# A change to a kernel

A Trainium2 kernel in raw Bass. Each change is traced through the code before it is run; then its result is given, and at the end why.

## The inputs

From the reference program:

~~~python
D_MODEL = 1024
BATCH = 1
SEQ = 256
DEPTH = 2
CTX_LEN = 256
GRID_W = 64
N_MIXERS = 2
N_LAYERS_A = (DEPTH + 1) // 2
N_LAYERS_B = DEPTH // 2
BRANCH_WIDTH = D_MODEL
DA_HEAD_DIM = 64
DA_HEADS = BRANCH_WIDTH // (2 * DA_HEAD_DIM)
DA_QK_WIDTH = DA_HEADS * 2 * DA_HEAD_DIM
DA_IN_WIDTH = 2 * DA_QK_WIDTH + 2 * BRANCH_WIDTH
GQ_HEAD_DIM = 128
GQ_HEADS = BRANCH_WIDTH // GQ_HEAD_DIM
GQ_KV_HEADS = 2
GQ_Q_WIDTH = GQ_HEADS * GQ_HEAD_DIM
GQ_KV_WIDTH = GQ_KV_HEADS * GQ_HEAD_DIM
GQ_IN_WIDTH = GQ_Q_WIDTH + 2 * GQ_KV_WIDTH + BRANCH_WIDTH
ROPE_THETA = 10000.0
Q_BLOCK = 128
NORM_EPS = 1e-6
DEPTH_2 = 1
CHUNK = 64
HEAD_DIM = 64
MIX_WIDTH = D_MODEL
A_WIDTH = MIX_WIDTH // 2
B_WIDTH = MIX_WIDTH - A_WIDTH
A_HEADS = A_WIDTH // HEAD_DIM
B_HEADS = B_WIDTH // HEAD_DIM
KV_LATENT = 128
IDX_HEADS = 4
IDX_DIM = 32
TOPK_MAX = 256
NUM_BUCKETS = 32
MAX_DISTANCE = 128
ROPE_BASE = 10000.0
RMS_EPS = 1e-6
GN_EPS = 1e-5
IN_WIDTH = sum(IN_SIZES)
_drawn_inputs = setup_inputs
def setup_inputs(seed=0):
    out = dict(first_inputs(seed))
    for name, value in second_inputs(seed + 1).items():
        if name != "x":
            out[name + "_2"] = value
    return out
def setup_inputs(seed=0):
    import zlib
    import numpy as np
    out = dict(_drawn_inputs(seed))
    spreads = {}
    factors = {'b_qk_g': 3.729,
     'q_norm_w_2': 8.0,
     'k_norm_w_2': 8.0,
     'kv_norm_w_2': 8.0,
     'rel_bias_2': 14.674,
     'ret_gn_w_2': 103.063,
     'ret_gn_b_2': 93.225,
     'norm2_w_2': 13.773}
    for name, (base, spread) in spreads.items():
        noise = np.random.default_rng([zlib.crc32(name.encode()), seed]).standard_normal(out[name].shape)
        drawn = base * np.exp(spread * noise) if base else spread * noise
        out[name] = __import__('jax').numpy.asarray(drawn.astype(out[name].dtype))
    for name, factor in factors.items():
        out[name] = (out[name] * factor).astype(out[name].dtype)
    return out
~~~

## The kernel

This version passes the check below. Parts that the changes do not touch are left out, as marked.

~~~python
import math
from contextlib import ExitStack
import concourse.bass as bass
from concourse import mybir
F32 = mybir.dt.float32
F32R = mybir.dt.float32r
ALU = mybir.AluOpType
ACTF = mybir.ActivationFunctionType
AX_X = mybir.AxisListType.X
P = 128
D = 1024
KT = D // P
XT = 2
NT = 4
COLS = 512
HALF_KT = 4
RING = 3
RAW = 6
HEADS = 8
# ... lines 20 to 29 left out
C_SILU, C_PRE, C_ADAB, C_KV, C_SUB, N_COLS = 0, 16, 32, 80, 81, 82
FIRST, SECOND = range(HALF_KT), range(HALF_KT, KT)
class Sequence:
    def __init__(self, moved):
        self.moved, self.count, self.last = moved, {}, None
    def note(self, ins, sem):
        self.count[sem.name] = self.count.get(sem.name, 0) + 1
        self.last = (sem, self.count[sem.name])
    def freed(self, ins, name):
        self.last = self.moved(name)
# ... lines 40 to 48 left out
def loads_plan():
    def both(stage, c):
        return [(stage, c, h) for h in range(2)]
    plan = []
    for c in range(8):
        plan += both("in0", c)
        for t in range(NT):
            if (c, t) in BESIDE_IN0:
# ... lines 57 to 62 stand in the diff
            if stage == "in1" and c < 2:
                plan += both("ada1", 4 + c)
    for j in range(FFN_STEPS):
        plan += [("gu", j, 0), ("gu", j, 1)]
        if j > 0:
            plan.append(("down", j - 1, 0))
    plan.append(("down", FFN_STEPS - 1, 0))
    return plan
GEMM_CHUNKS = {"ada0": 4, "in0": 8, "ada0g": 2, "ada1": 6, "out0": 2, "in1": 5, "out1": 2, "in2": 6, "out2": 2}
def sparse_keys(t):
    return (t + 1) * P
def gemm_tiles(stage, chunk):
    if stage.startswith("ada"):
        return [0]
    if stage == "out0":
# ... lines 78 to 83 left out
STEPS0 = [(n // HEADS + XT * light, n % HEADS) for n in range(XT * HEADS) for light in range(2)]
TILES0 = [0, 2, 1, 3]
FEATURE_TILES = {"turn_o0": TILES0, "turn_o1": [0, 1], "turn_o2": [0, 1], "norm2": [0, 1], "norm3": [0, 1]}
BY_TILE = [(0, 0), (1, 0), (0, 1), (1, 1)]
# ... lines 88 to 93 stand in the diff
RESTS_BESIDE1 = {5: 0, 6: 1, 7: 0, 9: 1, 10: 0, 13: 1, 15: 0}
GATED_BESIDE1 = {4: (3, 0), 8: (3, 1), 11: (4, 0), 15: (4, 1)}
def banks_plan():
    order = {b: [] for b in range(8)}
    place = {}
    def put(name, bank):
        place[name] = (bank, len(order[bank]))
        order[bank].append(name)
# ... lines 102 to 109 left out
    def norm(stage, ks=range(KT)):
        for k in ks:
            put((stage, k), 2 + k % 4)
    def to_feature(stage, tiles):
        for n, t in enumerate(tiles):
# ... lines 115 to 121 left out
    for i, (s, n) in enumerate([(0, 0), (0, 1), (1, 0), (1, 1), (0, 2), (1, 2), (0, 3), (1, 3)]):
# ... lines 123 to 162 left out
    for pair in range(HALF_KT):
# ... lines 164 to 221 left out
    for j in range(FFN_STEPS):
        for t in range(XT):
            put(("gu", j, t), 4 + (t if j > 1 else j))
            put(("turn_h", j, t), 6 + t)
    return place
# ... lines 227 to 233 stand in the diff
    with ctx:
        def sb(name, shape, dt=F32):
            return ctx.enter_context(nc.sbuf_tensor(name, shape, dt))
        def sem(name):
            return ctx.enter_context(nc.semaphore(name))
        with ExitStack() as parts:
            rest_k = parts.enter_context(nc.sbuf_tensor("rest_k", [P, HEADS, NT * P], F32R))
            act_hi = parts.enter_context(nc.sbuf_tensor("act_hi", [P, KT, NT * P], F32R))
            act_lo = parts.enter_context(nc.sbuf_tensor("act_lo", [P, KT, NT * P], F32R))
            w_lo = parts.enter_context(nc.sbuf_tensor("w_lo", [P, RAW, 2048], F32R))
            parts.enter_context(nc.sbuf_tensor("w_hi_place", [P, RING, 2048], F32R))
            round_q = parts.enter_context(nc.sbuf_tensor("round_q", [P, HEADS, NT * P], F32R))
            round_k = parts.enter_context(nc.sbuf_tensor("round_k", [P, HEADS, NT * P], F32R))
            round_v = parts.enter_context(nc.sbuf_tensor("round_v", [P, NT, D], F32R))
            rest_q = parts.enter_context(nc.sbuf_tensor("rest_q", [P, NT * HEADS, P], F32R))
# ... lines 249 to 251 left out
        raw = sb("raw", [P, RAW, 2048])
# ... lines 253 to 320 left out
        psum = ctx.enter_context(nc.psum_tensor("psum", [P, 8, COLS], F32))
        toep_dram = nc.dram_tensor("toep_scratch", (HEADS, COLS), F32, kind="Internal").ap()
        landed = [sem(f"raw_landed{i}") for i in range(RAW)]
# ... lines 324 to 326 left out
        full = [sem(f"bank{b}_full") for b in range(8)]
# ... lines 328 to 354 left out
        s_qc, s_qx, s_again = sem("context_features_rounded"), sem("x_features_rounded"), sem("x_and_ctx_again")
        s_rot0, s_rest0 = sem("x_features_rotated"), sem("x_features_rest")
        s_idle, s_blockhi, s_blocklo = sem("idle_operands_ready"), sem("first_blocks_rounded"), sem("first_blocks_rest")
        s_hi0, s_f0, s_lo0 = sem("first_hi_ready"), sem("first_features_copied"), sem("first_lo_ready")
# ... lines 359 to 364 stand in the diff
            return gate0[:, s, c * COLS:(c + 1) * COLS]
        def mod_rows(l, c):
            if l == 0:
                return mrow[:, c * COLS:(c + 1) * COLS]
# ... lines 369 to 375 left out
        ss_post = {("out0", t): 12 + 2 * t for t in range(NT)}
        ss_post.update({("out1", t): 20 + 2 * t for t in range(XT)})
        ss_lat, ss_ka = 24, 26
        def half_src(stage, c, h):
            rows = slice(h * HALF_KT * P, (h + 1) * HALF_KT * P)
            def cut(w, lo, n):
                return w[rows, lo:lo + n].rearrange("(k p) n -> p k n", p=P)
            if stage == "ada0g":
# ... lines 384 to 390 left out
            if stage in ("out0", "out1"):
# ... lines 392 to 401 left out
        def half_size(key):
            stage, c, _ = key
            return HALF_KT * IN2[c][1] if stage == "in2" else 2048
        def half_width(key):
            stage, c, _ = key
            return IN2[c][1] if stage == "in2" else D if stage == "down" else COLS
        def as_blocks(g, buf, at):
            key = halves[g]
# ... lines 410 to 422 left out
        def split_parts(g):
            key = halves[g]
            at, size = load_no[key] % RAW, half_size(key)
            if key not in ASIDE:
                return [(w_hi[:, slots[g], 0:size], raw[:, at, 0:size], w_lo[:, at, 0:size])]
            parts = []
            for i, buf in enumerate((act_hi, act_lo)):
                r = slice(i * 1024, (i + 1) * 1024)
                parts.append((buf[:, HALF_KT:KT, XT * P:], raw[:, at, r].rearrange("p (k n) -> p k n", k=HALF_KT),
                              w_lo[:, at, r].rearrange("p (k n) -> p k n", k=HALF_KT)))
            return parts
        def raw_view(n):
            return raw[:, n % RAW, 0:half_size(loads[n])].rearrange("p (k n) -> p k n", n=half_width(loads[n]))
        ada0_bufs = [buf.rearrange("p (q k n) -> p q k n", q=2, k=HALF_KT)[:, q]
                     for buf in (act_hi_f32[:], kT[:].rearrange("p h n -> p (h n)"),
# ... lines 438 to 441 left out
        for g, (stage, c, h) in enumerate(halves):
# ... lines 443 to 445 left out
            elif h == 0:
                firsts += 1
                released[g] = (s_wused, firsts)
            else:
                key = (stage, c, 1) if stage == "gu" else (stage, c, gemm_tiles(stage, c)[-1])
                b, n = place[key]
                released[g] = (full[b], n + 1)
        slots, slot_free, last_in, in_ring = [], [], {}, 0
        for g, key in enumerate(halves):
            slots.append(RING if key in ASIDE else in_ring % RING)
            in_ring += key not in ASIDE
            last = last_in.get(slots[g])
            b, n = place[("in1", 2, NT - 1)]
            slot_free.append(released[last] if last is not None else (full[b], n + 1) if key in ASIDE else None)
# ... lines 460 to 470 stand in the diff
            elif h == 0:
                firsts += 1
                emptied[n] = (s_adaused, firsts)
            else:
                b, at = place[(stage, c, 0)]
                emptied[n] = (full[b], at + 1)
# ... lines 477 to 479 left out
        for key, width in ([(("norm0", t), 1) for t in range(NT)]
# ... lines 481 to 487 left out
                           + [(("gn", t), 8) for t in range(XT)] + [(("norm3", t), 1) for t in range(XT)]):
            pow_at[key] = (len(pows), n, width)
            pows.append((n, width))
            n += width
# ... lines 492 to 497 stand in the diff
            def load(dst, src, s):
                sp.dma_start(dst, src).then_inc(s, 16)
            def stream(n):
                if n >= RAW:
                    sp.wait_ge(*emptied[n - RAW])
                dst = raw_view(n)
                parts = half_src(*loads[n])
                if len(parts) == 1:
                    sp.dma_start(dst, parts[0]).then_inc(landed[n % RAW], 16)
                else:
                    for i, part in enumerate(parts):
                        sp.dma_start(dst[:, :, i * FFN_COLS:(i + 1) * FFN_COLS], part).then_inc(landed[n % RAW], 16)
            def modulation(c):
                for h in range(2):
# ... lines 512 to 517 stand in the diff
            modulation(0)
            stream(0)
            for t in range(XT):
                load(xs[:, XT + t, :], a["ctx"][0, t * P:(t + 1) * P, :], s_ctxin)
# ... lines 522 to 525 left out
            for n in range(2, RAW):
                stream(n)
            for n in range(RAW, len(loads)):
                if loads[n] == ("ada1", 1, 0):
                    b, at = place[("ada0", 1, 0)]
# ... lines 531 to 536 stand in the diff
                    for t in range(NT):
                        src = a["x"] if t < XT else a["ctx"]
                        load(xs[:, t, :], src[0, (t % XT) * P:(t % XT + 1) * P, :], s_again)
                    load(k_flat[:, 0:D], a["ada_b"][0, 2 * D:3 * D].partition_broadcast(P), s_par1)
# ... lines 541 to 543 left out
                if loads[n] == ("out1", 0, 0):
                    sp.wait_ge(s_res, NT)
                    load(gain2, a["norm1_w_2"][0].partition_broadcast(P), s_gain2)
                if loads[n] == ("gu", 0, 0):
                    b, at = place[("ret_s", HEADS - 1)]
                    sp.wait_ge(full[b], at + 1)
                    load(gain3, a["norm2_w_2"][0].partition_broadcast(P), s_gain3)
                if loads[n] == ("in2", 0, 0):
                    b, at = place[("pv1", XT * HEADS - 1)]
                    sp.wait_ge(full[b], at + 1)
                    load(onehot, a["k_onehot"], s_onehot)
                if loads[n] == ("in2", 3, 0):
                    b, at = place[("bias",)]
                    sp.wait_ge(free[b], at + 1)
                    sp.dma_start(toep_dram, toep).then_inc(s_toepw, 16)
                if loads[n] == ("in2", 5, 0):
                    sp.wait_ge(s_xn, xn_base["norm2"] + XT)
                    load(decay, a["k_decay"], s_par2)
                    sp.wait_ge(s_toepw, 16)
# ... lines 563 to 568 left out
            for t in range(XT):
                for c in range(2):
                    r = slice(c * COLS, (c + 1) * COLS)
                    sp.wait_ge(s_outr, 2 * t + c + 1)
                    sp.dma_start(out[0, t * P:(t + 1) * P, r], xs[:, t, r]).then_inc(s_store, 16)
            sp.wait_ge(s_store, 32 * XT)
        def bank_full(name):
            return full[place[name][0]]
        def bank_free(name):
            return free[place[name][0]]
        def finished(name):
            b, n = place[name]
            return full[b], n + 1
# ... lines 582 to 584 left out
        def tile_cols(t, n=1):
            return slice(t * P, (t + n) * P)
        def features1(stage, k):
            return sc[:, 4 + k % 4, 0:XT * P] if stage == "norm1" else v_flat[:, 2048 + XT * P * (k % 4):2048 + XT * P * (k % 4 + 1)]
# ... lines 589 to 599 stand in the diff
            n = 2 * (2 * c + s)
            return [round_q[:, n + i, :] for i in range(2)]
        def query_rstd(p):
            t, h = divmod(p, HEADS)
            n0 = pow_at[("qk1", h // 4, t)][1] + h % 4
            return rstd[:, n0:n0 + 1]
        def queries1(h, t):
            return [round_q[:, h, tile_cols(XT * rest + t)] for rest in range(2)]
        def keys1(h, cols1):
            return [round_k[:, h, cols1], round_v[:, h, COLS + cols1.start:COLS + cols1.stop]]
        def turned1(c, t):
            if c < 2:
                return [b for b in queries1(slice(4 * c, 4 * c + 4), t)] + [float(P) ** -0.5]
            return keys1(slice(0, 2), tile_cols(t)) + [1.0]
# ... lines 614 to 621 left out
        for stage, count in (("turn_o0", 8), ("norm1", 8), ("norm1c", 8), ("turn_o1", 4), ("norm2", 4),
                             ("turn_o2", 4), ("norm3", 4), ("hidden", 2 * FFN_STEPS)):
# ... lines 624 to 626 left out
        act_of = {"in0": "norm0", "out0": "turn_o0", "in1": "norm1", "out1": "turn_o1", "in2": "norm2",
# ... lines 628 to 644 left out
        def _(pe):
            def begin(name):
                b, n = place[name]
                if n:
                    pe.wait_ge(free[b], n)
                return psum[:, b, :]
            def act_ready(stage, c, t, k):
                src = act_of[stage]
# ... lines 653 to 659 left out
                elif src in act_base:
                    if t == 0:
                        pe.wait_ge(s_act, act_base[src] + k + 1)
                elif k % HALF_KT == 0:
                    pe.wait_ge(*moved((src, t, k // HALF_KT)))
            def gemm_unit(stage, c, t, ks=range(KT)):
# ... lines 666 to 669 left out
                for k in ks:
# ... lines 671 to 675 left out
                    hi, lo = hi_block(g0 + h, kk), lo_block(g0 + h, kk)
                    if stage == "in0" and c in BY_FEATURES:
# ... lines 678 to 682 left out
                        elif k == KT - 1:
                            mm.then_inc(bank_full(name), 1)
# ... lines 685 to 691 left out
                    if k == HALF_KT - 1 and t == (gemm_tiles(stage, c)[-1] if stage != "gu" else XT - 1):
# ... lines 693 to 713 left out
            def mod_columns(l, c):
                rows = mod_rows(l, c)
# ... lines 716 to 722 left out
            def gate_row(l, s, c):
# ... lines 724 to 731 left out
                hi, lo = gate_parts(s, c)
                pe.matmul(o, ones[:], hi, start=True, stop=False)
                pe.matmul(o, ones[:], lo, start=False, stop=True).then_inc(bank_full(name), 1)
            def norm(stage, ks=range(KT)):
# ... lines 736 to 749 left out
                for k in ks:
# ... lines 751 to 753 left out
                    mm.then_inc(bank_full((stage, k)), 1)
            def norm_tile(stage, t):
                pe.wait_ge(s_xn, xn_base[stage] + t + 1)
                for h in range(2):
# ... lines 758 to 761 left out
                    mm.then_inc(bank_full((stage, t, h)), 1)
            def to_feature(stage, tiles, src, parts=(0, 1)):
                for t in tiles:
                    pe.wait_ge(s_tok, tok_base[stage] + feature_no(stage, t) + 1)
                    for h in parts:
# ... lines 767 to 771 left out
                        mm.then_inc(bank_full((stage, t, h)), 1)
            def turn(name, blocks=4):
# ... lines 774 to 777 left out
                mm.then_inc(bank_full(name), 1)
            def turn_probs(name, src, blocks):
# ... lines 780 to 782 left out
                mm.then_inc(bank_full(name), 1)
# ... lines 784 to 791 left out
            pe.transpose(o[:, 0:16], vecs[0:16, :], ident[0:16, 0:16]).then_inc(bank_full(("silu",)), 1)
            stay_awake(1, 6)
            pe.wait_ge(s_cst, 1)
            def norm0_part(n, s):
# ... lines 796 to 801 left out
                mm.then_inc(bank_full(name), 1)
# ... lines 803 to 807 left out
            pe.transpose(o[:, 0:N_COLS], vecs[0:N_COLS, :], ident[0:N_COLS, 0:N_COLS]).then_inc(bank_full(("cols",)), 1)
# ... lines 809 to 832 left out
                        gemm_unit("in0", 0, t, ks=range(2 * n, 2 * n + 2))
            for t in range(XT):
                gemm_unit("in0", 0, t, ks=range(6, KT))
            def scores0(p):
# ... lines 837 to 851 stand in the diff
                    gemm_unit("in0", c, t, ks=range(KT) if c else range(6, KT))
                if (c, t) in BESIDE_IN0:
                    for h in range(2):
                        ada_half(*BESIDE_IN0[(c, t)], h)
                if (c, t) in COLUMNS_IN0:
                    mod_columns(1, COLUMNS_IN0[(c, t)])
                if (c, t) == (5, 2):
                    pe.wait_ge(s_rest0, len(units0))
                    scores0(0)
                    scores0(1)
            def values0(p):
                t, h = STEPS0[p]
                blocks = NT if t < XT else XT
                pe.wait_ge(*moved(("t0", p)))
                o = begin(("pv0", p))
# ... lines 867 to 870 left out
                mm.then_inc(bank_full(("pv0", p)), 1)
            for p in range(NT * HEADS):
                pe.wait_ge(s_comb, p + 1)
                turn_probs(("t0", p), sc[:, 4 + p % 2, :], XT if STEPS0[p][0] >= XT else NT)
# ... lines 875 to 921 left out
            def scores1(p):
# ... lines 923 to 928 left out
                pe.matmul(o, q_lo, k_hi, start=False, stop=True).then_inc(bank_full(("s1", p)), 1)
# ... lines 930 to 978 left out
            def index_dots(t):
                for i in range(4):
                    rows = slice(32 * i, 32 * i + 32)
# ... lines 982 to 1031 left out
            def scores2(t, *steps):
# ... lines 1033 to 1035 left out
                for p, e in o:
                    rows = slice(64 * e, 64 * e + 64)
# ... lines 1038 to 1116 left out
            def down(j, tiles=range(XT)):
# ... lines 1118 to 1120 left out
                for t in tiles:
                    pe.wait_ge(*moved(("turn_h", j, t)))
                    for c in range(2):
                        w = slice(c * COLS, (c + 1) * COLS)
                        o = down_out[(t, c)]
                        for i in range(2):
                            k = 2 * (j % 2) + i
                            x_hi, x_lo = act_hi[:, k, tile_cols(XT + t)], act_lo[:, k, tile_cols(XT + t)]
                            hi, lo = hi_columns(g, i, c), lo_block(g, i)[:, w]
# ... lines 1130 to 1153 left out
        def _(act):
            seq = Sequence(moved)
            done_halves = [0]
            def split_through(g):
                while done_halves[0] <= min(g, len(halves) - 1):
                    n = done_halves[0]
                    at, size = load_no[halves[n]], half_size(halves[n])
# ... lines 1161 to 1163 left out
                    for hi, weights, _ in split_parts(n):
                        ins = act.activation(hi, weights, ACTF.Copy)
# ... lines 1166 to 1176 left out
            def square_sum(name, src, dst_junk, accum=None):
                act.wait_ge(*seq.last)
                if accum is None:
                    ins = act.activation(dst_junk, src, ACTF.Square)
                else:
                    ins = act.activation(dst_junk, src, ACTF.Square, accum_out=accum)
                assert seq.count.get(s_sq.name, 0) == sq_no[name], name
                seq.note(ins.then_inc(s_sq, 1), s_sq)
            def first_hi(n, s):
# ... lines 1186 to 1188 left out
                tokens = tile_cols(XT * s, XT)
                for i, k in enumerate((2 * n, 2 * n + 1)):
                    ps = psum[:, place[name][0], tile_cols(XT * i, XT)]
                    scale, bias = mod[:, 0, 0, k, s:s + 1], mod[:, 0, 1, k, s:s + 1]
                    seq.note(act.activation(act_hi[:, k, tokens], ps, ACTF.Identity, scale=scale, bias=bias).then_inc(s_hi0, 1), s_hi0)
# ... lines 1194 to 1198 left out
            def round_block(h, kk):
                g, at = h, load_no[halves[h]]
                act.wait_ge(landed[at % RAW], landed_at[at])
                hi, weights = (part[:, kk * COLS:(kk + 1) * COLS] for part in split_parts(g)[0][0:2])
                done = s_whi if kk == HALF_KT - 1 else s_blockhi
                seq.note(act.activation(hi, weights, ACTF.Copy).then_inc(done, 1), done)
                if kk == HALF_KT - 1:
                    done_halves[0] += 1
            def to_feature(stage, tiles, parts=(0, 1)):
                for t in tiles:
                    act.wait_ge(*finished(features_used(stage, t)))
                    for h in parts:
                        act.wait_ge(*finished((stage, t, h)))
                        ps = psum[:, place[(stage, t, h)][0], :].rearrange("p (k n) -> p k n", k=HALF_KT)
                        dst = act_hi[:, h * HALF_KT:(h + 1) * HALF_KT, tile_cols(t)]
                        if stage == "turn_o0":
                            ins = act.activation(dst, ps, ACTF.Identity, scale=cols[:, C_SUB:C_SUB + 1], bias=zero[:])
                        else:
                            ins = act.activation(dst, ps, ACTF.Copy)
                        seq.note(ins.then_inc(s_h, 1), s_h)
            def move(dst, name, n=COLS, scale=1.0, wait_for=None):
# ... lines 1220 to 1222 left out
                src = psum[0:dst.shape[0], place[name][0], 0:n]
                if len(dst.shape) == 3:
                    src = src.rearrange("p (k n) -> p k n", k=dst.shape[1])
                seq.freed(act.activation(dst, src, ACTF.Copy, scale=scale).then_inc(bank_free(name), 1), name)
            def tanh_half(dst, name, n=COLS):
                act.wait_ge(*finished(name))
                seq.note(act.activation(dst, psum[:, place[name][0], 0:n], ACTF.Tanh, scale=0.5).then_inc(s_tanh, 1), s_tanh)
            def load(dst, src, s):
                act.dma_start(dst, src).then_inc(s, 16)
# ... lines 1232 to 1236 left out
            seq.note(act.activation(silu_t[:, 1, :], silu_t[:, 0, :], ACTF.Tanh, scale=0.5).then_inc(s_silu, 1), s_silu)
# ... lines 1238 to 1265 left out
            round_block(1, 3)
            move(mod_rows(0, 3), ("ada0", 3, 0))
            first_hi(3, 0)
# ... lines 1269 to 1284 stand in the diff
                    act.wait_ge(s_summed, 2)
                if 1 <= n <= len(units0):
                    round_x(n - 1)
                if 0 <= n < len(units0):
# ... lines 1289 to 1295 left out
            def exp0(p):
                t = STEPS0[p][0]
# ... lines 1298 to 1301 left out
                for s in range(2):
                    b = place[("s0", p, s)][0]
                    seq.freed(act.activation(sc[:, 2 * (p % 2) + s, 0:n], psum[:, b, 0:n], ACTF.Exp,
                                                 bias=nmax[:, p % 2, s:s + 1], accum_out=rsum[:, p % 2, s:s + 1]).then_inc(bank_free(("s0", p, s)), 1), ("s0", p, s))
            def out0(p):
                t, h = STEPS0[p]
# ... lines 1308 to 1311 left out
                seq.note(act.activation(vecs[:], psum[:, place[("pv0", p)][0], 0:P], ACTF.Square, scale=r,
# ... lines 1313 to 1331 left out
            seq.note(act.activation(lam_s[:, 2:4], lam_s[:, 0:2], ACTF.Exp).then_inc(s_lamout, 1), s_lamout)
# ... lines 1333 to 1348 left out
            def out_unit(stage, c, t):
# ... lines 1350 to 1352 left out
                if c == 0:
                    seq.note(act.activation(y_tok[:, t, 0:COLS], ps, ACTF.Copy).then_inc(s_a, 1), s_a)
                act.wait_ge(*seq.last)
                n0 = ss_post[(stage, t)]
                ins = act.activation(zbuf[:, NT - 1, 0:COLS] if c else sc[:, 7, :], ps, ACTF.Square, accum_out=ss[:, n0 + c:n0 + c + 1])
                if c == 0:
                    seq.freed(ins.then_inc(bank_free(name), 1), name)
                else:
                    seq.note(ins.then_inc(s_psq, 1), s_psq)
# ... lines 1362 to 1365 left out
            def norm_square(stage, t, at):
                act.wait_ge(s_res, at + 1)
# ... lines 1368 to 1373 left out
            def modulated1(stage, k):
# ... lines 1375 to 1381 left out
                scale, bias = mod[:, 1, 0, k, s:s + 1], mod[:, 1, 1, k, s:s + 1]
# ... lines 1383 to 1388 left out
                ins = act.activation(features1(stage, k), ps, ACTF.Identity, scale=scale, bias=bias)
# ... lines 1390 to 1410 left out
            def move_turned1(name):
                _, c, t = name
                hi, _, scale = turned1(c, t)
# ... lines 1414 to 1451 left out
            def round_piece(i):
# ... lines 1453 to 1459 left out
                ins = act.activation(hi, weights, ACTF.Copy)
# ... lines 1461 to 1513 left out
            def latent_parts(t):
# ... lines 1515 to 1517 left out
                seq.note(act.activation(cT[:, tile_cols(t)], tp[:, 0:P], ACTF.Copy,
                                         scale=cols[:, C_KV:C_KV + 1]).then_inc(s_a, 1), s_a)
                seq.note(act.activation(iqT[:, tile_cols(t)], tp[:, P:2 * P], ACTF.Copy).then_inc(s_a, 1), s_a)
                seq.freed(act.activation(ikT[:, tile_cols(t)], tp[:, 2 * P:3 * P], ACTF.Copy).then_inc(bank_free(nm), 1), nm)
            def index_relus(t):
                for i in range(4):
# ... lines 1524 to 1526 left out
                    seq.freed(act.activation(relus[:, t, i, 0:n], psum[:, place[nm][0], 0:n], ACTF.Relu,
                                             scale=32.0 ** -0.5).then_inc(bank_free(nm), 1), nm)
# ... lines 1529 to 1633 left out
        def _(pool):
# ... lines 1635 to 1660 left out
        def _(dve):
            seq = Sequence(moved)
            done_halves = [0]
            def split_through(g):
                while done_halves[0] <= min(g, len(halves) - 1):
                    n = done_halves[0]
                    dve.wait_ge(s_whi, n + 1)
                    for hi, weights, rest in split_parts(n):
                        ins = dve.tensor_tensor(rest, weights, hi.bitcast(F32), ALU.subtract)
# ... lines 1670 to 1680 left out
            def split_piece(i):
                n = done_halves[0]
                parts = split_parts(n)
# ... lines 1684 to 1689 left out
                ins = dve.tensor_tensor(rest, weights, hi.bitcast(F32), ALU.subtract)
# ... lines 1691 to 1716 left out
            def to_feature(stage, tiles, parts=(0, 1)):
                for t in tiles:
                    dve.wait_ge(*finished(features_used(stage, t)))
                    for h in parts:
# ... lines 1721 to 1724 left out
                        lo, hi = act_lo[:, r, tile_cols(t)], act_hi[:, r, tile_cols(t)].bitcast(F32)
                        if stage == "turn_o0":
                            ins = dve.scalar_tensor_tensor(out=lo, in0=ps, scalar=cols[:, C_SUB:C_SUB + 1], in1=hi,
                                                           op0=ALU.mult, op1=ALU.subtract)
                        else:
                            ins = dve.tensor_tensor(lo, ps, hi, ALU.subtract)
                        seq.freed(ins.then_inc(bank_free(name), 1), name)
            def rope(src, table, heads, half, dst, src_name=None, on_done=None):
# ... lines 1733 to 1745 left out
                ins = dve.tensor_tensor(tb[:, :, 1, :], x[:, :, 0, :], sins[1], ALU.mult)
# ... lines 1747 to 1775 left out
            seq.freed(dve.tensor_copy(cols[:, 16:N_COLS], psum[:, place[("cols",)][0], 16:N_COLS]).then_inc(bank_free(("cols",)), 1), ("cols",))
# ... lines 1777 to 1779 left out
            def mod_sums(l, c):
# ... lines 1781 to 1787 left out
                seq.freed(dve.tensor_tensor(mod[:, l, 1 - w, r], ps, b, ALU.add).then_inc(bank_free(nm), 1), nm)
# ... lines 1789 to 1794 left out
            def first_sums(n):
# ... lines 1796 to 1799 left out
                for w in range(2):
                    b0 = C_ADAB + KT * w + 2 * n
                    b = cols[:, b0:b0 + 2].unsqueeze(2).broadcast_to((P, 2, 2))
                    ins = dve.tensor_tensor(mod[:, 0, 1 - w, r], ps[:, 2 * w:2 * w + 2], b, ALU.add)
                    if w:
                        seq.freed(ins.then_inc(bank_free(nm), 1), nm)
                    else:
                        seq.note(ins.then_inc(s_v, 1), s_v)
# ... lines 1808 to 1811 left out
            def first_lo(n, s):
                name = ("norm0", s, n)
                tokens = tile_cols(XT * s, XT)
                dve.wait_ge(*seq.last)
                for i, k in enumerate((2 * n, 2 * n + 1)):
                    if i:
                        dve.wait_ge(s_hi0, feature0_no(s, k) + 1)
                        seq.freed(dve.tensor_scalar(sc[:, 4 + k % 4, tokens], psum[:, place[name][0], tile_cols(XT * i, XT)],
                                                    mod[:, 0, 0, k, s:s + 1], mod[:, 0, 1, k, s:s + 1], ALU.mult, ALU.add)
                                  .then_inc(bank_free(name), 1), name)
# ... lines 1822 to 1824 left out
                    seq.note(dve.tensor_tensor(act_lo[:, k, tokens], sc[:, 4 + k % 4, tokens], act_hi[:, k, tokens].bitcast(F32),
                                               ALU.subtract).then_inc(s_lo0, 1), s_lo0)
            def split_block(h, kk):
# ... lines 1828 to 1834 left out
                seq.note(dve.tensor_tensor(rest, weights, hi.bitcast(F32), ALU.subtract).then_inc(done, 1), done)
# ... lines 1836 to 1854 left out
            split_block(1, 3)
            first_sums(3)
            first_lo(3, 0)
            first_lo(3, 1)
# ... lines 1859 to 1869 stand in the diff
                x = psum[:, place[name][0], 0:XT * P]
                ta, tb = sc[:, 3, 0:XT * P], sc[:, 4, 0:XT * P]
                dve.wait_ge(*seq.last)
                seq.note(dve.tensor_tensor(ta, x, rope_cos, ALU.mult).then_inc(s_v, 1), s_v)
# ... lines 1874 to 1887 stand in the diff
                    rotate0(n)
                if 1 <= n <= len(units0):
                    rest_x(n - 1)
                if (c, t) in COLUMNS_IN0:
                    mod_sums(1, COLUMNS_IN0[(c, t)])
            def gate_block(c, s, k):
                h, kk = divmod(k, HALF_KT)
                if kk == 0 and not s:
                    if c:
                        n = load_no[("ada0g", c, h)]
                        dve.wait_ge(landed[n % RAW], landed_at[n])
                    elif not h:
                        dve.wait_ge(s_gatein, 32)
                w = raw_view(load_no[("ada0g", c, h)])[:, kk, :] if c else gate_place[h][:, kk, :]
                value, total = cols[:, 8 * s + k:8 * s + k + 1], gate_sum(s, c)
                dve.wait_ge(*seq.last)
                if k:
                    ins = dve.scalar_tensor_tensor(out=total, in0=w, scalar=value, in1=total, op0=ALU.mult, op1=ALU.add)
                else:
                    ins = dve.tensor_scalar(total, w, value, None, ALU.mult)
                done = s_summed if k == KT - 1 else s_v
                seq.note(ins.then_inc(done, 1), done)
            def unit_in0(c, t):
# ... lines 1911 to 1913 left out
                for chunk, k in SUMMED_IN0.get((c, t), ()):
# ... lines 1915 to 1932 left out
            seq.note(dve.tensor_scalar(neg_lambda, lam_s[:, 3:4], LAMBDA_INIT, lam_s[:, 2:3], ALU.subtract,
                                        ALU.subtract).then_inc(s_v, 1), s_v)
            def max0(p):
                n = XT * P if STEPS0[p][0] >= XT else NT * P
                dve.wait_ge(*finished(("s0", p, 0)))
                dve.wait_ge(*finished(("s0", p, 1)))
                b = place[("s0", p, 0)][0]
                seq.note(dve.tensor_reduce(nmax[:, p % 2, :], psum[:, b:b + 2, 0:n], AX_X, ALU.max, negate=True).then_inc(s_mx, 1), s_mx)
            def comb0(p):
                n = XT * P if STEPS0[p][0] >= XT else NT * P
                dve.wait_ge(*moved(("s0", p, 0)))
                dve.wait_ge(*moved(("s0", p, 1)))
# ... lines 1945 to 1956 left out
            def gate_z(dst, name):
                dve.wait_ge(s_tanh, n_tanh[0] + 1)
                n_tanh[0] += 1
                seq.freed(dve.scalar_tensor_tensor(out=dst, in0=dst, scalar=1.0, in1=psum[:, place[name][0], :],
                                                       op0=ALU.add, op1=ALU.mult).then_inc(bank_free(name), 1), name)
            n_tanh = [0]
            def sub_mean(t):
                dve.wait_ge(s_hsq, STEPS0.index((t, HEADS - 1)) + 1)
                n0 = 32 + 8 * t
                mean_power(("sub", t), ss[:, n0:n0 + 8], 8, 1.0 / P)
            def gated(t, heads=range(HEADS)):
                dve.wait_ge(*moved(("pv0", STEPS0.index((t, HEADS - 1)))))
# ... lines 1969 to 2012 left out
            for c in range(2):
                for s in range(2):
                    hi, lo = gate_parts(s, c)
# ... lines 2016 to 2110 left out
            def turned_rest1(n):
                name = ("turn1", *units1[n])
                c, t = units1[n]
                hi, lo, scale = turned1(c, t)
# ... lines 2115 to 2122 left out
            def rotate1(c, t):
                n, w = unit_no[(c, t)], 4 if c < 2 else 2
                name = ("in1", c, t)
                key = ("qk1", c, t)
# ... lines 2127 to 2519 left out
    rows, cols = tok // 64, tok % 64
# ... lines 2521 to 2525 left out
    half = 32
# ... lines 2527 to 2549 left out
def kernel(**inputs):
# ... lines 2551 to 2559 left out
    for key, v in arrays.items():
        args[key[3:]] = nc.dram_tensor(key, v.shape, mybir.dt.from_np(v.dtype), kind="ExternalInput").ap()
# ... lines 2562 to 2565 left out
~~~

## The check

Each version is built for the chip and then run in the instruction-level simulator with its race detector on. The run must end, and the outputs must be finite and agree with the reference within bounds. A version can fail by a data race, a semaphore race, a deadlock, NaN or inf, wrong values, a read of memory that it has not written, or a refusal by the build. The simulator fills memory that was never written with NaN and refuses most reads of bytes that still belong to an earlier tile.

## Change 1, to the kernel above

~~~diff
--- before.py
+++ after.py
@@ -57,6 +57,8 @@
                 plan += both(*BESIDE_IN0[(c, t)])
         if c == 4:
             plan += both("ada0g", 1)
+        elif c == 6:
+            plan.append(("doubled", 0, 0))
     for stage, chunks in (("out0", 2), ("in1", 5), ("out1", 2), ("in2", 6), ("out2", 2)):
         for c in range(chunks):
             plan += both(stage, c)
@@ -88,6 +90,7 @@
 ASIDE = {("out1", 1, 1), ("in2", 1, 1), ("in2", 3, 1), ("out2", 0, 0), ("gu", 0, 0), ("down", 0, 0)}
 BESIDE_ATTENTION0 = {p: (6 + p // 16, (p // 4) % NT, [range(0, 1), range(1, 4), range(4, 5), range(5, 8)][p % 4])
                      for p in range(NT * HEADS)}
+DOUBLED_BEFORE = {("out0", 0, 0): range(2, 4), ("out0", 0, 1): range(4, 9), ("out0", 1, 0): range(9, 16)}
 SPLITS_BESIDE0 = [4, 14, 18, 30]
 RESTS_BESIDE0 = {5: 0, 7: 1, 15: 0, 17: 1, 19: 0, 27: 1}
 ROUND_BESIDE1 = {1: 0, 2: 1, 4: 0, 5: 1, 8: 0, 9: 1}
@@ -227,7 +230,7 @@
 def block_kernel(nc, a, out):
     loads = loads_plan()
     load_no = {key: n for n, key in enumerate(loads)}
-    halves = [key for key in loads if not key[0].startswith("ada")]
+    halves = [key for key in loads if not key[0].startswith("ada") and key[0] != "doubled"]
     half_no = {key: g for g, key in enumerate(halves)}
     place = banks_plan()
     ctx = ExitStack()
@@ -359,6 +362,7 @@
         s_res, s_yret = sem("residual_ready"), sem("retention_head_done")
         s_sumused, s_summed, s_sumsplit = sem("summed_half_used"), sem("gate_sum_ready"), sem("gate_sum_split")
         s_gatein = sem("first_gate_chunk_in")
+        s_doubled = [sem(f"doubled_queries{i}") for i in range(2)]
         N_CIN, N_VEC, N_LATE = 3, 4, 9
         mrow1g = gate0[:, 0, :]
         def gate_sum(s, c):
@@ -460,11 +464,14 @@
             last_in[slots[g]] = g
         landed_at, n_landed = {}, [0] * RAW
         for n, (stage, c, h) in enumerate(loads):
-            n_landed[n % RAW] += 32 if stage == "gu" else 16
+            n_landed[n % RAW] += 32 if stage == "gu" else 0 if stage == "doubled" else 16
             landed_at[n] = n_landed[n % RAW]
         emptied, firsts = {}, 0
         for n, (stage, c, h) in enumerate(loads):
-            if stage == "ada0g":
+            if stage == "doubled":
+                b, at = place[("s0", NT * HEADS - 1, 1)]
+                emptied[n] = (full[b], at + 1)
+            elif stage == "ada0g":
                 emptied[n] = (s_sumused, h + 1)
             elif not stage.startswith("ada"):
                 emptied[n] = released[half_no[(stage, c, h)]]
@@ -492,6 +499,9 @@
         assert n <= 128
         def bank(name, n=COLS):
             return psum[:, place[name][0], 0:n]
+        LOW, HIGH = slice(0, 64), slice(64, P)
+        doubled_at = load_no[("doubled", 0, 0)] % RAW
+        doubled = w_lo[:, doubled_at, :].rearrange("p (s r i n) -> p s r i n", s=2, r=4, i=2)
         block = ctx.enter_context(nc.Block())
         @block.sync
         def _(sp):
@@ -512,6 +522,20 @@
                     n = 2 * c + h
                     for w, src in enumerate(half_src("ada0", c, h)):
                         sp.dma_start(ada0_bufs[n][:, :, w * 2 * P:(w + 1) * 2 * P], src).then_inc(ada0_landed[n], 16)
+            def doubled_queries(pair):
+                t, h = STEPS0[2 * pair]
+                if pair == 0:
+                    sp.wait_ge(s_rest0, HEADS)
+                elif pair >= 2:
+                    b, at = place[("s0", 2 * pair - 3, 1)]
+                    sp.wait_ge(full[b], at + 1)
+                r = slice(2 * (pair % 2), 2 * (pair % 2) + 2)
+                tokens = round_q[:, h, :].rearrange("p (s t n) -> p s t n", s=2, t=XT)[:, :, t, :].bitcast(F32)
+                rests = rest_q[:, 2 * pair:2 * pair + 2, :].bitcast(F32)
+                for s, own in enumerate((LOW, HIGH)):
+                    for half in (LOW, HIGH):
+                        sp.dma_start(doubled[half, s, r, 0, :].bitcast(F32), tokens[own]).then_inc(s_doubled[pair % 2], 16)
+                        sp.dma_start(doubled[half, s, r, 1, :].bitcast(F32), rests[own]).then_inc(s_doubled[pair % 2], 16)
             load(silu_t[0:8, 0, :], a["c"].rearrange("a (k p) -> (a k) p", p=P), s_cin)
             load(silu_t[8:16, 0, :], a["c_ctx"].rearrange("(k p) -> k p", p=P), s_cin)
             load(ident[:], a["k_ident"], s_cin)
@@ -531,6 +555,13 @@
                     sp.wait_ge(full[b], at + 1)
                     for h in range(2):
                         load(gate_place[h], half_src("ada0g", 0, h)[0], s_gatein)
+                if loads[n][0] == "doubled":
+                    sp.wait_ge(*emptied[n - RAW])
+                    for pair in range(2):
+                        doubled_queries(pair)
+                    continue
+                for pair in DOUBLED_BEFORE.get(loads[n], ()):
+                    doubled_queries(pair)
                 if loads[n] == ("out0", 1, 0):
                     b, at = place[("s0", NT * HEADS - 1, 1)]
                     sp.wait_ge(full[b], at + 1)
@@ -589,11 +620,14 @@
         units0 = [(c, t) for c in BY_FEATURES for t in range(NT)]
         rest_steps = rest_q[:].rearrange("p (t h s) n -> p t h s n", t=XT, h=HEADS)
         rope_cos, rope_sin = sc[:, 0, 0:XT * P], sc[:, 0, XT * P:]
+        def by_tile(features):
+            return features.rearrange("p (t n) -> p t n", t=XT)
         def features0(n, s):
             h, tokens = n % HEADS, tile_cols(XT * s, XT)
             if n < HEADS:
-                return round_q[:, h, tokens].rearrange("p (t n) -> p t n", t=XT), rest_steps[:, :, h, s, :], 0.125
-            return [buf[:, h, tokens].rearrange("p (t n) -> p t n", t=XT) for buf in (round_k, rest_k)] + [1.0]
+                return [(slice(0, P), by_tile(round_q[:, h, tokens]), rest_steps[:, :, h, s, :])], 0.125
+            return [(own, by_tile(buf[own, h, tokens]), by_tile(buf[other, h, tokens]))
+                    for buf, own, other in ((round_k, LOW, HIGH), (rest_k, HIGH, LOW))], 1.0
         def rotated0(n):
             return sc[:, 1, XT * P * (n % 2):XT * P * (n % 2 + 1)]
         def gate_parts(s, c):
@@ -837,15 +871,13 @@
                 t, h = STEPS0[p]
                 keys = slice(0, NT * P) if t < XT else slice(XT * P, NT * P)
                 n = keys.stop - keys.start
-                o = [begin(("s0", p, s)) for s in range(2)]
-                for i in range(3):
-                    for s in range(2):
-                        rows = slice(64 * s, 64 * s + 64)
-                        q = rest_q[rows, p, :] if i == 2 else round_q[rows, h, tile_cols(t)]
-                        k = (rest_k if i == 1 else round_k)[rows, h, keys]
-                        mm = pe.matmul(o[s][:, 0:n], q, k, start=(i == 0), stop=(i == 2))
-                        if i == 2:
-                            mm.then_inc(bank_full(("s0", p, s)), 1)
+                pe.wait_ge(s_doubled[p // 2 % 2], 128 * (p // 4 + 1))
+                for s in range(2):
+                    o = begin(("s0", p, s))
+                    k = (round_k, rest_k)[s][:, h, keys]
+                    for i in range(2):
+                        mm = pe.matmul(o[:, 0:n], doubled[:, s, p % 4, i, :], k, start=(i == 0), stop=(i == 1))
+                    mm.then_inc(bank_full(("s0", p, s)), 1)
             units = [(c, t) for c in range(6) for t in range(NT)]
             for n, (c, t) in enumerate(units):
                 if n >= XT:
@@ -1269,16 +1301,18 @@
             first_hi(3, 1)
             split_through(2)
             def round_x(n):
-                dst, _, scale = features0(n, 0)
+                parts, scale = features0(n, 0)
                 act.wait_ge(s_rot0, n + 1)
-                src = rotated0(n).rearrange("p (t n) -> p t n", t=XT)
-                seq.note(act.activation(dst, src, ACTF.Copy, scale=scale).then_inc(s_qx, 1), s_qx)
+                for own, dst, _ in parts:
+                    ins = act.activation(dst, by_tile(rotated0(n)[own]), ACTF.Copy, scale=scale)
+                seq.note(ins.then_inc(s_qx, 1), s_qx)
             def round_context(n):
-                dst, _, scale = features0(n, 1)
+                parts, scale = features0(n, 1)
                 name = ("in0", *units0[n])
                 act.wait_ge(*finished(name))
-                src = psum[:, place[name][0], XT * P:].rearrange("p (t n) -> p t n", t=XT)
-                seq.note(act.activation(dst, src, ACTF.Copy, scale=scale).then_inc(s_qc, 1), s_qc)
+                for own, dst, _ in parts:
+                    ins = act.activation(dst, by_tile(psum[own, place[name][0], XT * P:]), ACTF.Copy, scale=scale)
+                seq.note(ins.then_inc(s_qc, 1), s_qc)
             def unit0(c, t):
                 n = (c - BY_FEATURES[0]) * NT + t
                 if n == HEADS:
@@ -1859,11 +1893,12 @@
             split_through(2)
             dve.wait_ge(s_par, 16)
             def rest_x(n):
-                hi, lo, scale = features0(n, 0)
+                parts, scale = features0(n, 0)
                 dve.wait_ge(s_qx, n + 1)
-                src = rotated0(n).rearrange("p (t n) -> p t n", t=XT)
-                seq.note(dve.scalar_tensor_tensor(out=lo, in0=src, scalar=scale, in1=hi.bitcast(F32), op0=ALU.mult,
-                                                  op1=ALU.subtract).then_inc(s_rest0, 1), s_rest0)
+                for own, hi, lo in parts:
+                    ins = dve.scalar_tensor_tensor(out=lo, in0=by_tile(rotated0(n)[own]), scalar=scale, in1=hi.bitcast(F32),
+                                                   op0=ALU.mult, op1=ALU.subtract)
+                seq.note(ins.then_inc(s_rest0, 1), s_rest0)
             def rotate0(n):
                 name = ("in0", *units0[n])
                 dve.wait_ge(s_qc, n + 1)
@@ -1874,14 +1909,15 @@
                 for q in range(4):
                     to, at = slice(32 * q, 32 * q + 32), slice(32 * (q ^ 1), 32 * (q ^ 1) + 32)
                     seq.note(dve.tensor_tensor(tb[to], x[at], rope_sin[at], ALU.mult).then_inc(s_v, 1), s_v)
-                hi, lo, scale = features0(n, 1)
-                context = psum[:, place[name][0], XT * P:].rearrange("p (t n) -> p t n", t=XT)
+                parts, scale = features0(n, 1)
                 dve.wait_ge(*seq.last)
                 if n >= 2:
                     dve.wait_ge(s_qx, n - 1)
                 seq.note(dve.tensor_tensor(rotated0(n), ta, tb, ALU.add).then_inc(s_rot0, 1), s_rot0)
-                seq.freed(dve.scalar_tensor_tensor(out=lo, in0=context, scalar=scale, in1=hi.bitcast(F32), op0=ALU.mult,
-                                                   op1=ALU.subtract).then_inc(bank_free(name), 1), name)
+                for own, hi, lo in parts:
+                    ins = dve.scalar_tensor_tensor(out=lo, in0=by_tile(psum[own, place[name][0], XT * P:]), scalar=scale,
+                                                   in1=hi.bitcast(F32), op0=ALU.mult, op1=ALU.subtract)
+                seq.freed(ins.then_inc(bank_free(name), 1), name)
             def unit0(c, t):
                 n = (c - BY_FEATURES[0]) * NT + t
                 if 0 <= n < len(units0):
~~~

### Trace

1. The diff in order.
 - `loads_plan`: one entry `("doubled", 0, 0)` after chunk 6 of `in0`; every later load number rises by one.
 - `DOUBLED_BEFORE`: pairs 2-3, 4-8 and 9-15 ahead of three `out0` loads.
 - `halves`: excludes the entry.
 - `s_doubled`: two new semaphores.
 - `landed_at`, `emptied`: zero increment for the entry; it empties at the last `s0` bank.
 - `LOW`, `HIGH`, `doubled`: a view of one `w_lo` slot as (2, 4, 2, 128).
 - SP: `doubled_queries` and its calls.
 - `features0`: a list of parts; keys change layout.
 - PE `scores0`: two 128-row matmuls per softmax half, not three 64-row ones.
 - ACT `round_x`, `round_context`; DVE `rest_x`, `rotate0`: loops over the parts.

2. View and indices. 2·4·2·128 = 2048, exactly one `w_lo` slot, so space does not grow. `STEPS0[p]` has n = p//2 and light = p%2. For pair 0, t=0, h=0; `tokens` picks tiles 0 and 2, and `rest_q[:, 0:2]` is (t 0, h 0, s 0 and 1). Pair 9: n=9, t=1, h=1; `rest_steps` index 1·16+1·2 = 18 = 2·pair. Pair 15: rows 30, 31. The slot is `2 * (pair % 2)` plus light; PE reads `p % 4`: p=19 gives 3, and pair 9 writes 2 and 3. Each DMA moves [64, 2, 128] on both sides. Indices agree.

3. Arithmetic of the new scores. `round_k` gets key rows 0-63 rounded in LOW and their rests in HIGH; `rest_k` gets rows 64-127 rounded in HIGH and rests in LOW. `doubled[half, s, r, 0]` receives `tokens[own]` in both halves; i=1 receives the query rests. The contraction over 128 rows gives q_hi·(k_hi+k_lo), then q_lo·(k_hi+k_lo). That is the old three terms plus the small rest product. For s=1 the row order HIGH/LOW does not matter, because both halves of `doubled` hold the same query rows. Values hold.

4. Semaphore counts. A pair issues 2·2·2 = 8 DMAs of 16, so 128. PE waits `128 * (p // 4 + 1)` on `s_doubled[p // 2 % 2]`: p=0 gives 128 on 0; p=2 gives 128 on 1; p=18 (pair 9) gives 640 on 1, the fifth odd pair; p=31 gives 1024 on 1. Can pair+2 increments help meet pair's wait? Pair 2 waits `("s0", 1, 1)` full; that matmul follows PE's own wait for 128. For pair P the wait is on p=2P-3, the last step of pair P-2. So all eight DMAs have landed before more are issued, which meets the Trainium skill's DMA warning about two transfers in flight sharing a semaphore: only the full count is ever used.

5. Reuse of the `doubled` rows. PE reads of pair P-2 end with the s=1 matmul of step 2P-3. The skill's TensorE page says matmuls start and complete in program order, so its increment covers the earlier reads. Overwriting is ordered.

6. Sources of the DMAs. Pair 0 waits `s_rest0` at 8, the eight query heads. Are context columns written? `round_x` waits `s_rot0`, which DVE gives after waiting `s_qc`, so the rounded context precedes it. The context rest is a DVE instruction in `rotate0(n)`, ahead of `rest_x(n)` on the same engine; ScalarE and VectorE queues are strict FIFO by the PSUM page, and the increment sits on the later instruction. The same FIFO covers the first of two key parts, where only the last has an increment. PE still waits `s_rest0` at `len(units0)` for the keys. Closed.

7. Operands. The DVE rest for keys reads `rotated0(n)[own]` and `hi` in `own`, the same start quadrant, and writes `other`. The neighbouring rope line `tb[to], x[at], rope_sin[at]` likewise shifts the output by quadrants. The context form has one PSUM input. The DMAs bitcast both sides to F32, so no cast falls to SP. The bytes are copies of values already written as F32R. Whether the builder asks a matmul's F32R bytes to be written under that dtype is not settled: the Trainium skill does not say. That stays a residual risk.

8. The `w_lo` slot before first use. SP waits `emptied[n - RAW]`. If load n-6 is a half, that is its PE release; if it is an `ada` load, SP already waited the release of n-12 before streaming n-6. So old PE reads are over. The next user of the slot is n+6, whose stream waits the last `s0` full; the split follows its landing. No half is split into slot n. Closed.

9. Deadlock at the first scores. PE stops at `(5, 2)` in `scores0(0)` until pair 0 lands, which needs `emptied[n-6]`. What is n-6? Loads n-2, n-1 are `in0` 6. If nothing is beside chunk 5, n-4 and n-3 are `in0` 5, and n-6, n-5 are `ada0g` 1; n-6 empties with `s_sumused` 1, DVE's sums of k 0..3. If a load stood beside chunk 5, n-6 would be `in0` 5 half 0, released at tile 3, after the stop: a cycle. `BESIDE_IN0` and `SUMMED_IN0` are left out. `GEMM_CHUNKS` has six `ada1` chunks, of which two go beside `in1`, so four stand in `in0`. The `ada1` 1 load also carries the gate chunk whose two sums ACT awaits at `n == HEADS`, so that one is early. Printed lines show no cycle, yet do not exclude one.

10. Deadlock later. With `out0` 0 0 as n+3, n+1 and n+2 wait n-5 and n-4, the latter freed at `(5, 3)`, after scores 0 and 1; scores 2 and 3 use pair 1, issued before. Pairs 2 and 3 wait s0 of 1 and 3. Pairs 4 to 8 wait s0 up to 13. Then `out0` 0 1 (n+4) waits `in0` 6 half 0, freed in the chunk 6, tile 3 piece holding k=3, p=13 by `BESIDE_ATTENTION0` (`range(1, 4)`). Step 18 needs pair 9, issued after that. With scores running two steps ahead, as the two early calls suggest, p=13 needs scores through about 15, pair 7, already in the earlier batch. Pairs 9 to 15 wait s0 15 to 27. `out0` 1 0 then waits the last s0, as before, and all pairs are already issued. It closes with that split of batches.

11. Later loads. For m above n+6, `m - RAW` names the same predecessor as before; `out0` 1 1 (n+6) waits the last s0, which SP already waited one load earlier. `landed_at` adds 0 for the entry, matching no DMA on `landed`. Stage 1 overwrites `round_q` only after PE scores, whose waits on `s_doubled` cover the DMA reads.

12. Weighing. Counts, indices, layout and overwrites close. The riskiest new access is the SP wait on `emptied[n - RAW]` ahead of pair 0 while PE stands at `(5, 2)`; for s reuse the line `place[("s0", 2 * pair - 3, 1)]` closes it, while the first wait rests on omitted tables. A deadlock there is the main alternative, then a builder refusal over F32R bytes. The forecast is a pass.

Verdict before the run: it passes the check (chance of passing: 72 in 100).

### Result

The version passed the check. It also gave the right result on a Trainium2 chip.

## Why change 1 passed

A near version deadlocked:

~~~text
DeadlockException: Deadlock detected!
simulate(): machine quiescent with 43 timeline(s) still parked — deadlock:
  core 0 I-2341: parked on SemWait { wait: SyncWait { sync_type: semaphore, id: 115, ant_name: Some("w_lo_ready"), wait_mode: sem_ge_imm, wait_value: Some(20), wait_reg: None }, receive_overhead_ns: 29 }
  core 0 I-292: parked on SemWait { wait: SyncWait { sync_type: semaphore, id: 116, ant_name: Some("w_first_half_used"), wait_mode: sem_ge_imm, wait_value: Some(10), wait_reg: None }, receive_overhead_ns: 0 }
[cut]
~~~

From that version to this one:

~~~diff
--- before.py
+++ after.py
@@ -465,5 +465,5 @@
         landed_at, n_landed = {}, [0] * RAW
         for n, (stage, c, h) in enumerate(loads):
-            n_landed[n % RAW] += 32 if stage == "gu" else 16
+            n_landed[n % RAW] += 32 if stage == "gu" else 0 if stage == "doubled" else 16
             landed_at[n] = n_landed[n % RAW]
         emptied, firsts = {}, 0
~~~

The easiest place to break was the accounting for a slot in the `raw` ring that receives no data. The new entry `("doubled", 0, 0)` occupies a load number, but SP does `continue` for it before `stream(n)`: its DMAs write `doubled`, a view of `w_lo`, and increment `s_doubled`, never `landed[n % RAW]`. The line that keeps the totals right is `n_landed[n % RAW] += 32 if stage == "gu" else 0 if stage == "doubled" else 16`.

The near version differs in that line alone and adds 16 for the entry. From then on, `landed_at` for every later load in that residue of `RAW` is 16 above what the DMAs deliver. The first such load is the entry's number plus 6. A reader waiting on `landed[at % RAW], landed_at[at]` waits for 16 more than that load can bring, and the next load in the slot waits for the slot to empty.

The message shows two of 43 parked timelines, on `w_lo_ready` at 20 and `w_first_half_used` at 10; these are likely downstream of the missing split. The wait on `landed` itself is not in the printed part. The deciding rule, that a wait's value must not exceed the increments actually issued, comes from the code.

The trace in hindsight. Step 11 decided it: `landed_at` "adds 0 for the entry, matching no DMA on `landed`". It closed the real risk, though step 12 ranked another wait as riskiest.

Step 4 holds in "the last step of pair P-2": pair P-2 covers steps 2P-4 and 2P-3, and "Pair 2 waits `("s0", 1, 1)` full" agrees. 

Steps 9 and 10 rested on the left-out `BESIDE_IN0`, `SUMMED_IN0` and a guessed order of scores; the pass settles that no cycle arises there. It also settles step 7's doubt about the bytes under `F32R`: the build accepted them, and the chip gave the right result.

To carry over. When an entry without its own data transfer joins a list that numbers ring slots, check that every running total over that list counts only increments some instruction really issues for it.
